# A change to a kernel

A Trainium2 kernel in raw Bass. Each change is traced through the code before it is run; then its result is given, and at the end why.

## The inputs

From the reference program:

~~~python
D_MODEL = 1024
BATCH = 1
SEQ = 256
DEPTH = 1
D_MIX = D_MODEL
HEAD_DIM = 64
SB_HEADS = 8
SB_WIDTH = SB_HEADS * HEAD_DIM
SG_HEADS = 8
SG_WIDTH = SG_HEADS * HEAD_DIM
D_IN = 3 * SB_WIDTH + 2 * SG_WIDTH
CHUNK = 128
Q_BLOCK = 128
N_GROUPS = 4
EXPERTS_PER_GROUP = 8
TOP_K = 2
D_EXPERT = 512
EPS = 1e-6
DA_HEADS = 4
DA_DIM = 64
NSA_HEADS = 8
NSA_GROUPS = 2
NSA_DIM = 64
NSA_CMP_BLOCK = 32
NSA_SEL_BLOCK = 64
NSA_TOPN = 16
NSA_WINDOW = 512
NSA_CMP_HIDDEN = 256
MEM_LEN = 256
CA_HEADS = 4
CA_DIM = 128
PEER_HEADS = 8
PEER_NKEYS = 128
PEER_EXPERTS = PEER_NKEYS * PEER_NKEYS
PEER_DKEY = 256
PEER_TOPK = 16
PEER_CHUNK = 128
DA_QK = DA_HEADS * 2 * DA_DIM
DA_V = DA_HEADS * 2 * DA_DIM
NSA_Q = NSA_HEADS * NSA_DIM
NSA_KV = 6 * NSA_GROUPS * NSA_DIM
NSA_G = NSA_HEADS * 3
IN_SIZES = (DA_QK, DA_QK, DA_V, NSA_Q, NSA_KV, NSA_G, D_MODEL, D_MODEL)
IN_TOTAL = DA_QK * 2 + DA_V + NSA_Q + NSA_KV + NSA_G + 2 * D_MODEL
_drawn_inputs = setup_inputs
def setup_inputs(seed=0):
    out = dict(first_inputs(seed))
    for name, value in second_inputs(seed + 1).items():
        if name != "x":
            out[name + "_2"] = value
    return out
def setup_inputs(seed=0):
    import zlib
    import numpy as np
    out = dict(_drawn_inputs(seed))
    spreads = {}
    factors = {'sg_norm_g': 4.612,
     'b_spatial': 3.265,
     'sb_out_norm_g': 3.105,
     'sg_out_norm_g': 3.976,
     'ffn_norm_g': 2.678,
     'b_router_group': 4.22,
     'b_router_expert': 4.327,
     'norm_mix_2': 4.17,
     'diff_subln_2': 5.756,
     'nsa_cmp_pos_2': 3.514,
     'nsa_ck_w1_2': 2.689,
     'nsa_ck_w2_2': 2.679,
     'norm_cross_2': 8.0,
     'norm_mem_2': 8.0,
     'norm_ffn_2': 45.961,
     'norm_final_2': 8.027}
    for name, (base, spread) in spreads.items():
        noise = np.random.default_rng([zlib.crc32(name.encode()), seed]).standard_normal(out[name].shape)
        drawn = base * np.exp(spread * noise) if base else spread * noise
        out[name] = __import__('jax').numpy.asarray(drawn.astype(out[name].dtype))
    for name, factor in factors.items():
        out[name] = (out[name] * factor).astype(out[name].dtype)
    return out
~~~

## The kernel

This version passes the check below. Parts that the changes do not touch are left out, as marked.

~~~python
from contextlib import ExitStack
import concourse.bass as bass
from concourse import mybir
F32 = mybir.dt.float32
F32R = mybir.dt.float32r
U32 = mybir.dt.uint32
ALU = mybir.AluOpType
ACT = mybir.ActivationFunctionType
AX = mybir.AxisListType.X
EPS = 1e-6
SLOTS = 64
LOWS_BEFORE_SUB = 45
TURN, TAKE = 50, 52
D = 1024
NC_CONST = dict(ident=128, tri=128, neg=128, m01=128, negu=128, neg1=128, one=128, dist=384, cmpb=128, cmpv=16,
# ... lines 16 to 24 left out
    def up(self, name):
        assert self.names[self.count] == name, (self.names[self.count], name)
        self.count += 1
        return self.sem, 1
    def at(self, name):
        return self.sem, self.value[name]
# ... lines 31 to 35 left out
    def up(self):
        self.count += 1
        return self.sem, 1
    def at(self):
        return self.sem, self.count
class Bump:
    def __init__(self, t, lo, hi):
        self.t, self.at, self.hi = t, lo, hi
# ... lines 44 to 50 left out
def program(nc, x, const, small, rows, w_in, w_sp, w_out, w_r, w_gate, w_up, w_down, mem, w_in2, ck1, ck2,
            w_a, w_b, w_out2, w_cq, w_ckv, w_co, w_pq, subk, peer_u, peer_v, fin2, out):
    with ExitStack() as ctx:
# ... lines 54 to 58 left out
        def rounded(name, over, at, n):
            return nc.alloc_sbuf_tensor_at(name, [128, n], F32R, offset=place[over] + 4 * at)
        def sem(name):
            return ctx.enter_context(nc.semaphore(name))
        AR = sb("AR", [128, 8 * 4096])
        Wk = sb("Wk", [128, 9216])
# ... lines 65 to 71 left out
        WMt = sb("WM", [128, 256], F32R)
# ... lines 73 to 82 left out
        ident = co["ident"]
        H = Hs[:, :].rearrange("p (t d) -> p t d", t=2)
        XS = XSs[:, :].rearrange("p (t d) -> p t d", t=2)
        XZ = AR[:, 7 * 4096:7 * 4096 + 2048].rearrange("p (t d) -> p t d", t=2)
        NT = NTs[:, :].rearrange("p (c t) -> p c t", c=8)
        WR = Wk[:, 8900:9188].rearrange("p (c n) -> p c n", c=8)
        HI = [rounded(f"HI{i}", "AR", (4 + i) * 4096, 4096) for i in range(2)]
        LO = [rounded(f"LO{i}", "AR", i * 4096, 4096) for i in range(4)]
        XHt, XLt = rounded("XH", "XSs", 0, 2048), rounded("XL", "NTs", 0, 2048)
        X2 = tuple(v[:, :].rearrange("p (c t) -> p c t", c=8) for v in (XHt, XLt))
        def P(b, n=1):
            return PSt[:, b * 512:(b + n) * 512]
        def bc(ap, shape):
            return ap.broadcast_to(shape)
# ... lines 97 to 100 left out
        loads, ring_uses = {}, [0] * 7
        ring = [sem(f"ring{i}") for i in range(7)]
        def piece(name, src, slot, half=None):
            ring_uses[slot] += 1
# ... lines 105 to 111 stand in the diff
            piece(f"ed{ex}", w_down[ex].rearrange("(h p c) n -> p h (c n)", h=2, c=2), (3 * ex + 4) % 7)
        for n, (name, src, half) in enumerate((
                ("b0", w_in2[0], 0), ("b1", w_in2[1], 1), ("b2", w_in2[2], 0), ("b3", w_in2[3], 1), ("b4", w_in2[4], 0),
                ("b5", w_in2[5], 1), ("ck0", ck1[0], None), ("ck1", ck1[1], None), ("b6", w_in2[6], 0), ("b7", w_in2[7], 1),
# ... lines 116 to 118 left out
            piece(name, src, n % 4, half)
        load_order = list(loads)
        def arrived(name):
            return loads[name][3]
        def raw(name):
            s = loads[name][1]
            return AR[:, s * 4096:s * 4096 + 4096] if s < 6 else Wk[:, 4800:8896]
        def load_piece(sp, name, behind=2):
            i = load_order.index(name)
            if i >= behind:
                sp.wait_ge(*arrived(load_order[i - behind]))
            src, dst = loads[name][0], raw(name)
            to = dst.rearrange("p (a n) -> p a n", a=src.shape[1]) if len(src.shape) == 3 else dst
            sp.dma_start(to, src).then_inc(*(arrived(name)[0], 16))
# ... lines 133 to 144 left out
        def mm(pe, o, l, r, start, stop):
            return pe.matmul(o, l, r, start=start, stop=stop, skip_group_check=True)
        wm_set = sem("wm_set")
        def spare(pe, b, n):
            for _ in range(n):
                mm(pe, P(b)[:, 0:256], WMt[:, 0:128], WMt[:, :], True, True)
        def tr(pe, o, i, n=128):
            return pe.transpose(o, i, ident[0:n, 0:n])
# ... lines 153 to 168 left out
        def tokens(pe, name, X, o, tt, lows=None, xlows=None, tag=None, ncol=512):
# ... lines 170 to 182 left out
        def turn_pe(pe, src, steps, name):
            for c in range(8):
                for tt in range(2):
                    o = P(c // 2)[:, (c % 2) * 256 + tt * 128:(c % 2) * 256 + tt * 128 + 128]
                    t = tr(pe, o, src[:, tt, c::8])
# ... lines 188 to 197 left out
        def turn_dve(dve, X, gain, highs, steps, tag):
            for c in range(8):
                if c % 2 == 0:
                    dve.wait_ge(*highs.at(f"{tag}{c + 1}"))
                dve.scalar_tensor_tensor(X[1][:, c, :], chunk(c), 1.0 if gain is None else gain[:, c:c + 1],
                                         X[0][:, c, :].bitcast(F32), ALU.mult, ALU.subtract).then_inc(*steps.up(f"{tag}{c}"))
        def mean(dve, ss, width):
            return dve.tensor_scalar(ss, ss, 1.0 / width, EPS, ALU.mult, ALU.add)
        def square_sum(act, src, junk, ss):
            return act.activation(junk, src, ACT.Square, accum_out=ss)
        def square_sum_dve(dve, src, junk, ss):
            return dve.tensor_tensor_reduce(junk, src, src, 1.0, 0.0, ALU.mult, ALU.add, ss)
        def scaled(dve, o, i, s):
            return dve.tensor_scalar(o, i, s, None, ALU.mult)
# ... lines 212 to 221 left out
        ld_x, ld_id, ld_sm, ld_co, ld_rw, ld_wr, ld_ws = (sem(f"ld_{n}") for n in ("x", "id", "sm", "co", "rw", "wr", "ws"))
        a_pe = Steps(sem("a_pe"), [*split_steps("turn"), *fours("q"), *fours("k"), "z0", "z1", "z2", *twos("v"), *twos("g"), *twos("u"),
                                   "sum0", "sum1", "sum2", "space", "pv", *split_steps("turn2"), "r00", "r01", "r10", "r11"])
        a_act = Steps(sem("a_act"), ["sq", "xs0", "in0.0", "in0.1", "in0.2", *eights("x"), "in0.3", *split_steps("in1"), *fours("q"),
                                     *split_steps("in2"), *fours("k"), *split_steps("in4"), "abs", "exp", "ln0", "ln1", "ln2",
                                     *twos("v"), *split_steps("in3"), *twos("g"), "sqv", *split_steps("out0"), *twos("u"),
                                     "e0", "e1", "e2", *split_steps("out1"), "sqm", *eights("m")])
        a_dve = Steps(sem("a_dve"), ["ss", "mean", "xs1", "in0.0", "in0.1", *eights("x"), "in0.2", "in0.3", *split_steps("in1"),
                                     *split_steps("in2"), *split_steps("in4"), "sp0", "sp0m", "sp1", "sp2", "sp2m",
                                     *split_steps("in3"), *split_steps("out0"), "meanv", "vg", "min0", "min2",
                                     "mx0", "mx0u", "mx1", "mx1u", *split_steps("out1"), "meanm", "ms", *eights("m"),
                                     "r00", "r01", "r10", "r11"])
        a_pool = Steps(sem("a_pool"), ["ws"])
        wk = Bump(Wk, 0, 9200)
        w2 = Bump(AR, 6 * 4096, 8 * 4096)
# ... lines 237 to 245 left out
        def mixers_sp(sp):
            sp.dma_start(H, x.rearrange("(t p) d -> p t d", p=128)).then_inc(ld_x, 16)
            sp.dma_start(CO[:, 0:128], const[:, 0:128]).then_inc(ld_id, 16)
            sp.dma_start(SM[:, :], small).then_inc(ld_sm, 16)
            load_piece(sp, "in0")
            sp.dma_start(CO[:, 128:], const[:, 128:]).then_inc(ld_co, 16)
            sp.dma_start(RW[:, 0:1536], rows).then_inc(ld_rw, 16)
            sp.dma_start(WR, w_r.rearrange("p (c n) -> p c n", c=8)).then_inc(ld_wr, 16)
            sp.dma_start(WS, w_sp.rearrange("p (h t) -> p h t", h=8)).then_inc(ld_ws, 16)
            load_piece(sp, "in1")
            load_piece(sp, "in2")
# ... lines 257 to 269 stand in the diff
            pe.wait_ge(*a_act.at("xs0"))
            pe.wait_ge(*a_dve.at("xs1"))
            turn_pe(pe, XZ, a_pe, "turn")
            for m in range(4):
                if m >= 2:
                    pe.wait_ge(*a_act.at(f"q{m - 2}"))
                turned(pe, "in0", X2, P(m % 2)[:, 0:256], m, *((a_dve, a_dve, "x") if m == 0 else ())).then_inc(*a_pe.up(f"q{m}"))
            for m in range(4):
                if m >= 2:
                    pe.wait_ge(*a_act.at(f"k{m - 2}"))
                turned(pe, "in1", X2, P(2 + m % 2)[:, 0:256], m, *((a_dve,) if m == 0 else ())).then_inc(*a_pe.up(f"k{m}"))
            pe.wait_ge(*a_act.at("k3"))
            for b, (kt, qt) in enumerate(blocks):
# ... lines 283 to 286 left out
                t.then_inc(*a_pe.up(f"z{b}"))
            for name, tag, before in (("in2", "v", None), ("in4", "g", "v"), ("in3", "u", "g")):
                for tt in range(2):
                    if before:
                        pe.wait_ge(*a_act.at(f"{before}{tt}"))
                    tokens(pe, name, X2, P(6 + tt), tt, *((a_dve,) if tt == 0 else ())).then_inc(*a_pe.up(f"{tag}{tt}"))
            pe.wait_ge(ld_co, 16)
            pe.wait_ge(*a_dve.at("sp2m"))
            for b in range(3):
# ... lines 296 to 299 left out
                t.then_inc(*a_pe.up(f"sum{b}"))
            pe.wait_ge(*a_pool.at("ws"))
            pe.wait_ge(*a_dve.at("vg"))
            pe.wait_ge(*a_act.at("u1"))
# ... lines 304 to 306 left out
            t.then_inc(*a_pe.up("space"))
# ... lines 308 to 315 left out
            t.then_inc(*a_pe.up("pv"))
            spare(pe, 3, 16)
            pe.wait_ge(*a_dve.at("meanm"))
            spare(pe, 3, 24)
            pe.wait_ge(*a_dve.at("ms"))
            turn_pe(pe, MX, a_pe, "turn2")
            for j in range(2):
                for tt in range(2):
                    tokens(pe, f"out{j}", X2, P(4 + 2 * j + tt), tt, *((a_dve,) if tt == 0 else ()),
                           *((a_dve, "m") if j + tt == 0 else ())).then_inc(*a_pe.up(f"r{j}{tt}"))
        def mixers_act(act):
# ... lines 327 to 332 left out
            turn_act(act, X2, sm["g_attn"], a_act, "x", a_pe, "turn")
            high_quarters(act, "in0", a_act, range(3, 4))
            high_quarters(act, "in1", a_act)
            for m in range(4):
                act.wait_ge(*a_pe.at(f"q{m}"))
                act.activation(aq[:, m, :], P(m % 2)[:, 0:256], ACT.Copy, scale=0.125).then_inc(*a_act.up(f"q{m}"))
            high_quarters(act, "in2", a_act)
            for m in range(4):
                act.wait_ge(*a_pe.at(f"k{m}"))
                act.activation(ak[:, m, :], P(2 + m % 2)[:, 0:256], ACT.Copy, scale=1.0).then_inc(*a_act.up(f"k{m}"))
            high_quarters(act, "in4", a_act)
            for b in range(3):
                act.wait_ge(*a_pe.at(f"z{b}"))
# ... lines 346 to 356 left out
            for tt in range(2):
                act.wait_ge(*a_pe.at(f"v{tt}"))
                act.activation(AV[:, tt, :], P(6 + tt), ACT.Copy).then_inc(*a_act.up(f"v{tt}"))
            high_quarters(act, "in3", a_act)
            for tt in range(2):
                act.wait_ge(*a_pe.at(f"g{tt}"))
                act.activation(VG[:, tt, :], P(6 + tt), ACT.Gelu_apprx_tanh).then_inc(*a_act.up(f"g{tt}"))
            act.wait_ge(*a_act.at("g1"))
# ... lines 365 to 367 left out
            act.wait_ge(*a_pe.at("g1"))
            high_quarters(act, "out0", a_act)
            for tt in range(2):
                act.wait_ge(*a_pe.at(f"u{tt}"))
                act.activation(U1[:, tt, :], P(6 + tt), ACT.Gelu_apprx_tanh).then_inc(*a_act.up(f"u{tt}"))
            for b in range(3):
                l = T1[:, b * 1024:(b + 1) * 1024]
                if b == 1:
                    act.wait_ge(*a_pe.at("sum1"))
# ... lines 377 to 380 left out
            high_quarters(act, "out1", a_act)
            for tt in range(2):
                act.wait_ge(*a_pe.at("pv"))
                square_sum(act, P(tt), SPL[:, 1024 * tt:1024 * tt + 512], ST[:, 8 + tt:9 + tt])
                act.wait_ge(*a_dve.at("mx1u"))
                t = square_sum(act, MX[:, tt, 512:1024], SPL[:, 1024 * tt + 512:1024 * tt + 1024], ST[:, 10 + tt:11 + tt])
# ... lines 387 to 396 stand in the diff
            dve.wait_ge(*a_dve.at("ss"))
            mean(dve, ST[:, 0:2], D).then_inc(*a_dve.up("mean"))
            dve.wait_ge(*rms.at("x"))
            scaled(dve, XZ[:, 1, :], H[:, 1, :], ST[:, 1:2]).then_inc(*a_dve.up("xs1"))
# ... lines 401 to 407 left out
            for b, (kt, qt) in enumerate(blocks):
# ... lines 409 to 412 left out
                if kt == qt:
                    v = s.rearrange("p (h t) -> p h t", h=8)
                    dve.wait_ge(*a_dve.at(f"sp{b}"))
                    dve.tensor_tensor(v, v, bc(co["m01"].unsqueeze(1), [128, 8, 128]), ALU.mult).then_inc(*a_dve.up(f"sp{b}m"))
            for name in ("in3", "out0"):
# ... lines 418 to 422 left out
            for tt in range(2):
                t = dve.scalar_tensor_tensor(VG[:, tt, :], VG[:, tt, :], ST[:, 4 + tt:5 + tt], rw["sg"], ALU.mult, ALU.mult)
            t.then_inc(*a_dve.up("vg"))
            for b in (0, 2):
                v, zv = (t.rearrange("p (h t) -> p h t", h=8) for t in (T1[:, b * 1024:(b + 1) * 1024], P(2 * b, 2)))
                dve.wait_ge(*a_pe.at(f"sum{b}"))
                dve.tensor_tensor(v, zv, bc(co["neg"].unsqueeze(1), [128, 8, 128]), ALU.min).then_inc(*a_dve.up(f"min{b}"))
            dve.wait_ge(*a_pe.at("space"))
            dve.wait_ge(*a_act.at("u1"))
            for c in range(2):
                o = P(6, 2).rearrange("p (h c d) -> p h c d", h=8, c=2)[:, :, c, :]
                v, u = (t[:, c, a:].rearrange("p (h d) -> p h d", h=8) for t, a in ((MX, 512), (U1, 0)))
                dve.tensor_tensor(v, o, bc(sm["bsp"].unsqueeze(2), [128, 8, 64]), ALU.add).then_inc(*a_dve.up(f"mx{c}"))
                dve.wait_ge(*a_dve.at(f"mx{c}"))
                dve.tensor_tensor(v, v, u, ALU.mult).then_inc(*a_dve.up(f"mx{c}u"))
            low_quarters(dve, "out1", a_act, a_dve)
# ... lines 439 to 446 left out
            for j in range(2):
                for tt in range(2):
                    h = H[:, tt, j * 512:(j + 1) * 512]
                    dve.wait_ge(*a_pe.at(f"r{j}{tt}"))
                    dve.tensor_tensor(h, P(4 + 2 * j + tt), h, ALU.add).then_inc(*a_dve.up(f"r{j}{tt}"))
        def mixers_pool(pool):
# ... lines 453 to 456 left out
            pool.tensor_tensor(WS, WS, bc(co["tri"].unsqueeze(1), [128, 8, 128]), ALU.mult).then_inc(*a_pool.up("ws"))
# ... lines 458 to 465 left out
        m_dve_names = ["ss", "mean", "xs", *eights("nt"), *both(first), *both(second), *both(third), "rank0", "rank1",
                       "pg0.0", "pg0.1", *eights("x0."), "rest0", "rest1", "most", "flag"]
        for ex in range(32):
            g, k4 = ex // 4, ex % 4
# ... lines 470 to 476 stand in the diff
        m_dve_names += ["r00", "r01", "r10", "r11", "ss2", "mean2", "normed"]
        m_pe, m_act, m_dve = Steps(sem("m_pe"), m_pe_names), Steps(sem("m_act"), m_act_names), Steps(sem("m_dve"), m_dve_names)
        m_pool = Steps(sem("m_pool"), ["xl"])
        f_pe, f_act, f_dve = sem("f_pe"), sem("f_act"), sem("f_dve")
        f_ld = [sem(f"f_ld{i}") for i in range(3)]
        wk = Bump(Wk, 0, 4800)
        w2 = Bump(AR, 6 * 4096, 8 * 4096)
        XGH = rounded("XGH", "AR", 6 * 4096 + 6144, 2048)
        halves = tuple(v[:, :].rearrange("p (t d) -> p t d", t=2) for v in (XGH, XHt))
# ... lines 486 to 493 left out
        CB = wk(64, "p (t n) -> p t n", t=2)
        SL = wk(64, "p (t n) -> p t n", t=2)
        sc = wk(16, "p (k t) -> p k t", t=2)
        RK = wk(64, "p (t n) -> p t n", t=2)
# ... lines 498 to 505 stand in the diff
        YH = rounded("YH", "Wk", wk.at, 1024)[:, :].rearrange("p (b n) -> p b n", b=2)
        wk(1024)
        SLOT_GATE = wk(2)
        SG = w2(512, "p (b n) -> p b n", b=2)
        HM = w2(512, "p (b n) -> p b n", b=2)
# ... lines 511 to 523 stand in the diff
            load_piece(sp, "b1")
        def gather_pe(pe, g, s):
            b = g % 2
            o = P(7 if g else 4 + s).rearrange("p (c n) -> p c n", c=2)
# ... lines 528 to 534 stand in the diff
            pe.wait_ge(*m_dve.at("mean"))
            spare(pe, 3, 16)
            pe.wait_ge(*m_dve.at("xs"))
            for pair in range(4):
# ... lines 539 to 544 left out
            spare(pe, 6, 8)
# ... lines 546 to 549 left out
            spare(pe, 6, 12)
            pe.wait_ge(*m_dve.at("gone1"))
            spare(pe, 6, 14)
            pe.wait_ge(*m_dve.at("eone1"))
            spare(pe, 6, 10)
# ... lines 555 to 560 left out
            spare(pe, 3, 10)
# ... lines 562 to 565 left out
            spare(pe, 3, 8)
# ... lines 567 to 575 left out
                        t = mm(pe, P(2 * tt + j), to, YL[r, b, :], False, ex == 31)
                t.then_inc(*m_pe.up(f"add{ex}"))
            def gate_of_slots(ex):
                g, k4 = ex // 4, ex % 4
# ... lines 580 to 588 stand in the diff
                G = P(4 + b)
                wg, wu = (raw(f"{n}{ex}").rearrange("p (c n) -> p c n", c=8) for n in ("eg", "eu"))
                wd = raw(f"ed{ex}").rearrange("p (h c n) -> p h c n", h=2, c=2)
                xg = XG[:, g % 2, :, k4 * 64:k4 * 64 + 64]
                if k4 == 0:
                    pe.wait_ge(*m_dve.at(f"x{g}.7"))
                for w, z, name, step in ((wg, 0, f"eg{ex}", f"gate{ex}"), (wu, 256, f"eu{ex}", f"up{ex}")):
                    pe.wait_ge(*arrived(name))
                    for c in range(8):
                        for j in range(2):
                            t = mm(pe, G[64 * j:64 * j + 64, z:z + 256], xg[:, c, :], w[:, c, 256 * j:256 * j + 256], c == 0, c == 7)
                    t.then_inc(*m_pe.up(step))
                if ex:
                    add(ex - 1)
                gate_of_slots(ex)
                pe.wait_ge(*m_dve.at(f"h{ex}"))
# ... lines 605 to 613 stand in the diff
                        pe.wait_ge(*m_dve.at(f"pg{g + 1}.1"))
                        pe.wait_ge(*m_dve.at(f"x{g}.7"))
                    else:
                        pe.wait_ge(*m_dve.at(f"x{g + 1}.{2 * k4 - 1}"))
# ... lines 618 to 623 stand in the diff
                    for j in range(2):
                        t = mm(pe, P(6)[64 * j:64 * j + 64, :], ht[:, c // 2, c % 2, :], wd[:, c // 2, c % 2, 512 * j:512 * j + 512],
                               c == 0, c == 3)
                t.then_inc(*m_pe.up(f"y{ex}"))
            add(31)
        def experts_act(act):
            act.wait_ge(*a_dve.at("r11"))
            square_sum(act, H[:, 0, :], XS[:, 0, :], ST[:, 0:1]).then_inc(*m_act.up("sq"))
            act.wait_ge(*m_dve.at("xs"))
            act.activation(XGH[:, :], XSs[:, :], ACT.Copy).then_inc(*m_act.up("xh"))
            for tt in range(2):
                act.wait_ge(*m_dve.at(f"gneg{tt}"))
                act.activation(G8[:, tt, 0:4], LG[:, tt, 0:4], ACT.Exp, bias=sc[:, 0, tt:tt + 1],
                               accum_out=sc[:, 1, tt:tt + 1]).then_inc(*m_act.up(f"gexp{tt}"))
            for tt in range(2):
                act.wait_ge(*m_dve.at(f"eneg{tt}"))
                act.activation(M8[:, 0, tt, 0:2], M8[:, 1, tt, 0:2], ACT.Exp, bias=sc[:, 3, tt:tt + 1],
                               accum_out=sc[:, 4, tt:tt + 1]).then_inc(*m_act.up(f"eexp{tt}"))
            for ex in range(32):
                b, G = ex % 2, P(4 + ex % 2)
# ... lines 644 to 647 left out
                act.activation(SG[:, b, :], G[:, 0:256], ACT.Silu).then_inc(*m_act.up(f"silu{ex}"))
                act.wait_ge(*m_pe.at(f"turned{ex}"))
                act.activation(HP[:, b, :], G[:, 0:256], ACT.Copy).then_inc(*m_act.up(f"hp{ex}"))
# ... lines 651 to 653 left out
                act.activation(YH[:, b, :], P(6), ACT.Copy, scale=SLOT_GATE[:, b:b + 1]).then_inc(*m_act.up(f"ysh{ex}"))
            high_quarters(act, "b1", b_act)
        def route_dve(dve):
            steps = {
# ... lines 658 to 663 left out
                "ghot": lambda tt: dve.tensor_scalar(OG[:, tt, :], io[:, 0:4], XF[:, 0, tt, 0:1], None, ALU.is_equal),
                "gneg": lambda tt: scaled(dve, sc[:, 0, tt:tt + 1], M8[:, 0, tt, 0:1], -1.0),
                "gone": lambda tt: dve.reciprocal(sc[:, 2, tt:tt + 1], sc[:, 1, tt:tt + 1]),
                "masked": lambda tt: dve.tensor_tensor(EX[:, tt, :].rearrange("p (g n) -> p g n", g=4),
                                                       LG[:, tt, 4:36].rearrange("p (g n) -> p g n", g=4),
                                                       bc(OG[:, tt, :].unsqueeze(2), [128, 4, 8]), ALU.mult),
# ... lines 670 to 675 left out
                "share": lambda tt: dve.tensor_scalar(M8[:, 0, tt, 0:2], M8[:, 0, tt, 0:2], sc[:, 5, tt:tt + 1], sc[:, 2, tt:tt + 1],
                                                      ALU.mult, ALU.mult),
                "hot0": lambda tt: dve.tensor_scalar(OE[:, 0, tt, :], io[:, 0:8], XF[:, 1, tt, 0:1], None, ALU.is_equal),
                "hot1": lambda tt: dve.tensor_scalar(OE[:, 1, tt, :], io[:, 0:8], XF[:, 1, tt, 1:2], None, ALU.is_equal),
                "hots": lambda tt: dve.tensor_tensor(EX[:, tt, 0:8], OE[:, 0, tt, :], OE[:, 1, tt, :], ALU.add),
                "chosen": lambda tt: dve.tensor_tensor(SL[:, tt, :].rearrange("p (g n) -> p g n", g=4),
                                                       bc(EX[:, tt, 0:8].unsqueeze(1), [128, 4, 8]),
                                                       bc(OG[:, tt, :].unsqueeze(2), [128, 4, 8]), ALU.mult),
# ... lines 684 to 686 left out
                "gates": lambda tt: dve.tensor_tensor(CB[:, tt, :].rearrange("p (g n) -> p g n", g=4),
                                                      bc(EX[:, tt, 0:8].unsqueeze(1), [128, 4, 8]),
                                                      bc(OG[:, tt, :].unsqueeze(2), [128, 4, 8]), ALU.mult),
            }
            order = [*first, *second, *third]
            for k, name in enumerate(order):
                for tt in range(2):
                    if name == "logit":
                        dve.wait_ge(*m_pe.at(f"logit{tt}"))
                    elif name == "gone":
                        dve.wait_ge(*m_act.at(f"gexp{tt}"))
                    elif name == "eone":
                        dve.wait_ge(*m_act.at(f"eexp{tt}"))
                    else:
                        dve.wait_ge(*m_dve.at(f"{order[k - 1]}{tt}"))
# ... lines 702 to 711 stand in the diff
            dve.wait_ge(*m_pe.at(f"gather{g}.{s}"))
            for k in range(2):
                c = 2 * s + k
                scaled(dve, XG[:, g % 2, c, :], o[:, k, :], sm["g_ffn"][:, c:c + 1]).then_inc(*m_dve.up(f"x{g}.{c}"))
        def experts_dve(dve):
            dve.wait_ge(*a_dve.at("r11"))
            square_sum_dve(dve, H[:, 1, :], XS[:, 1, :], ST[:, 1:2]).then_inc(*m_dve.up("ss"))
            dve.wait_ge(*m_act.at("sq"))
# ... lines 720 to 732 left out
            dve.scalar_tensor_tensor(rkf, slf, -1000.0, P(0)[:, 0:64], ALU.mult, ALU.add).then_inc(*m_dve.up("rank0"))
# ... lines 734 to 741 left out
            dve.tensor_tensor(crf, crf, cbf, ALU.mult).then_inc(*m_dve.up("rest1"))
# ... lines 743 to 745 left out
            for ex in range(32):
                g, k4, b = ex // 4, ex % 4, ex % 2
                if k4 == 0 and g < 7:
# ... lines 749 to 758 stand in the diff
                    gathered_dve(dve, g + 1, k4)
                if ex == 31:
                    low_quarters(dve, "b0", b_act, b_dve, range(2, 4))
                dve.wait_ge(*m_act.at(f"ysh{ex}"))
                dve.scalar_tensor_tensor(YL[:, b, :], P(6), SLOT_GATE[:, b:b + 1], YH[:, b, :].bitcast(F32), ALU.mult,
# ... lines 764 to 769 left out
        def experts_pool(pool):
            rstd_pool(pool, m_dve.at("mean"), "ffn", 0, 2)
            pool.wait_ge(*m_act.at("xh"))
            pool.wait_ge(*m_pe.at("turn3"))
            pool.tensor_tensor(XHt[:, :], XSs[:, :], XGH[:, :].bitcast(F32), ALU.subtract).then_inc(*m_pool.up("xl"))
        rest_at = Bump(AR, 6 * 4096, 8 * 4096)
# ... lines 776 to 778 left out
        rest_places = [AR[:, 2 * 4096:3 * 4096], AR[:, 3 * 4096:4 * 4096], Wk[:, 4800:8896]]
# ... lines 780 to 783 left out
        def rest_sp(sp):
            with overflowed(sp):
                sp.wait_ge(*m_pe.at("add31"))
                for ex in range(32):
                    for k, (src, c) in enumerate(((w_gate[ex], 8), (w_up[ex], 8), (w_down[ex], 4))):
                        if ex:
                            sp.wait_ge(f_pe, 10 * (ex - 1) + (3, 4, 10)[k])
                        sp.dma_start(rest_places[k], src.rearrange("(p c) n -> p (c n)", c=c)).then_inc(f_ld[k], 16)
                sp.wait_ge(f_dve, 68)
        def rest_pe(pe):
            with overflowed(pe):
                pe.wait_ge(*m_dve.at("r11"))
# ... lines 796 to 829 left out
        def rest_dve(dve):
            with overflowed(dve):
                for ex in range(32):
                    for tt in range(2):
                        dve.wait_ge(f_act, 4 * ex + tt + 1)
                        dve.wait_ge(f_pe, 10 * ex + 2 * tt + 2)
                        dve.scalar_tensor_tensor(RHM[:, tt, :], RSG[:, tt, :], CR[:, tt, ex:ex + 1], P(5 + 2 * tt), ALU.mult,
                                                 ALU.mult).then_inc(f_dve, 1)
                dve.wait_ge(f_pe, 320)
                dve.wait_ge(*m_dve.at("r11"))
# ... lines 840 to 844 left out
        def first_end_act(act):
            act.wait_ge(*m_dve.at("r11"))
            square_sum(act, H[:, 0, :], XS[:, 0, :], ST[:, 0:1]).then_inc(*m_act.up("sq2"))
        def first_end_dve(dve):
            dve.wait_ge(*m_dve.at("r11"))
            square_sum_dve(dve, H[:, 1, :], XS[:, 1, :], ST[:, 1:2]).then_inc(*m_dve.up("ss2"))
            dve.wait_ge(*m_act.at("sq2"))
# ... lines 852 to 854 left out
            for tt in range(2):
                t = dve.scalar_tensor_tensor(H[:, tt, :], H[:, tt, :], ST[:, tt:tt + 1], rw["fin1"], ALU.mult, ALU.mult)
# ... lines 857 to 923 left out
        wk = Bump(Wk, 0, 9200)
        w2 = Bump(AR, 6 * 4096, 8 * 4096)
# ... lines 926 to 953 left out
        MX2 = tuple(rounded(n, "AR", at, 2048)[:, :].rearrange("p (c t) -> p c t", c=8)
                    for n, at in (("MH", 6 * 4096), ("ML", 6 * 4096 + 2048)))
        junk = AR[:, 6 * 4096:6 * 4096 + 2048].rearrange("p (t d) -> p t d", t=2)
        ld_mem = sem("ld_mem")
        def mixers2_sp(sp):
            for name, step in (("b2", m_pe.at("up30")), ("b3", m_pe.at("y30"))):
                sp.wait_ge(*step)
                load_piece(sp, name)
            sp.wait_ge(*m_dve.at("normed"))
            sp.dma_start(MM, mem.rearrange("(t p) d -> p t d", p=128)).then_inc(ld_mem, 16)
            for name, step in (("b4", b_pe.at("q3")), ("b5", b_pe.at("k3")),
# ... lines 965 to 967 left out
                sp.wait_ge(*step)
                load_piece(sp, name)
# ... lines 970 to 976 left out
        def mixers2_pe(pe):
            pe.wait_ge(*m_dve.at("r11"))
            spare(pe, 5, 12)
            pe.wait_ge(*m_dve.at("mean2"))
            spare(pe, 5, 20)
            pe.wait_ge(*m_dve.at("normed"))
            spare(pe, 5, 12)
            pe.wait_ge(*b_dve.at("mean"))
            spare(pe, 5, 14)
# ... lines 986 to 1005 left out
            def piece_pe(i):
# ... lines 1007 to 1033 left out
                elif i == 7:
                    pe.wait_ge(*b_act.at("vc"))
                    vcb = bc(VC.rearrange("p (g d) -> p g d", g=2).unsqueeze(2), [8, 2, 4, 64])
# ... lines 1037 to 1070 left out
            for n in range(27):
# ... lines 1072 to 1077 left out
                if n < FIRST_GATE:
                    spare(pe, 3, 10)
# ... lines 1080 to 1113 left out
                if n < FIRST_GATE:
                    spare(pe, 3, 10)
# ... lines 1116 to 1231 left out
        def mixers2_dve(dve):
# ... lines 1233 to 1242 left out
            for i in range(2):
                t = dve.tensor_tensor_reduce(S4[:, i, 0:64], lam[:, 128 * i:128 * i + 64], lam[:, 128 * i + 64:128 * i + 128], 1.0, 0.0,
                                             ALU.mult, ALU.add, lm[:, i:i + 1])
# ... lines 1246 to 1251 left out
            def piece_dve(i):
                if i == 0:
                    dve.wait_ge(*b_act.at("kv3"))
                    dve.tensor_tensor(KP[:, 0:16, :], kV[:, 0:2, :].rearrange("p g (c l) -> p (g c) l", l=32),
                                      bc(sm["pos"].unsqueeze(1), [128, 16, 32]), ALU.add).then_inc(*b_dve.up("tk"))
# ... lines 1257 to 1259 left out
                elif i == 8:
                    dve.wait_ge(*b_pe.at("spread"))
                    dve.tensor_tensor(BDV, P(6)[0:64, :], co["bd"][0:64, :], ALU.mult).then_inc(*b_dve.up("bd"))
                elif i == 10:
# ... lines 1264 to 1272 left out
                    dve.tensor_tensor(scf, scf, bc(csf[0].unsqueeze(2), [128, 16, 8]), ALU.subtract).then_inc(*b_dve.up("csub"))
                elif i == 12:
# ... lines 1275 to 1280 left out
                    dve.tensor_tensor(csf[3], csf[2], GT.rearrange("p t (h j) -> p (t h) j", j=3)[:, :, 0], ALU.mult).then_inc(
                        *b_dve.up("cgate"))
                elif i == 13:
                    for tt in range(2):
                        dve.tensor_tensor(SC[:, tt, :, :], SC[:, tt, :, :],
                                          bc(co["cmpv"][:, tt * 8:tt * 8 + 8].unsqueeze(1), [128, 8, 8]), ALU.mult).then_inc(
                            *b_dve.up(f"cval{tt}"))
                    dve.wait_ge(*b_dve.at("cval1"))
                    dve.tensor_tensor(scf, scf, bc(csf[3].unsqueeze(2), [128, 16, 8]), ALU.mult).then_inc(*b_dve.up("cw"))
            def weights(n):
                if n < 8:
# ... lines 1292 to 1300 left out
                    for tt, cs in tiles:
                        t = dve.scalar_tensor_tensor(S4[:, n % 4, cs], S4[:, n % 4, cs], den[:, n, tt:tt + 1], S4[:, (n + 1) % 4, cs],
                                                     ALU.mult, ALU.add)
                    t.then_inc(*b_dve.up(f"w{n}"))
                else:
# ... lines 1306 to 1310 left out
                    dve.tensor_tensor(den[:, n, :], den[:, n, :], GT[:, :, h * 3 + 1 + j], ALU.mult).then_inc(*b_dve.up(f"den{n}"))
# ... lines 1312 to 1315 left out
            for n in range(27):
# ... lines 1317 to 1319 left out
                if n < 24:
# ... lines 1321 to 1328 left out
                    dve.scalar_tensor_tensor(s, co["dist"], slope, P(n % 2)[:, 0:384], ALU.mult, ALU.add).then_inc(*b_dve.up(f"dist{n}"))
# ... lines 1330 to 1338 left out
                elif n == 14:
                    dve.wait_ge(*rms.at("o"))
                    for tt in range(2):
                        v, o = (t.rearrange("p (h d) -> p h d", h=4) for t in (OA[:, tt, :], P(4 + tt)))
                        t = dve.tensor_tensor(v, o, bc(ST[:, 16 + 4 * tt:20 + 4 * tt].unsqueeze(2), [128, 4, 128]), ALU.mult)
                    t.then_inc(*b_dve.up("oa"))
                elif n == 16:
                    dve.wait_ge(*b_pe.at("oturn"))
                    for c in range(4):
                        t = dve.tensor_scalar(OAT[:, c, :], P(4 + c // 2)[:, (c % 2) * 256:(c % 2) * 256 + 256], sm["g_sub"], 0.8,
                                              ALU.mult, ALU.mult)
# ... lines 1350 to 1361 left out
            def branches(tt):
                dve.wait_ge(*b_act.at(f"sig{tt}1"))
                for j in range(2):
                    cs = slice(j * 512, j * 512 + 512)
                    dve.wait_ge(*b_pe.at(f"a{tt}{j}"))
                    dve.tensor_tensor(SGA[:, tt, cs], SGA[:, tt, cs], P(4 + j), ALU.mult).then_inc(*b_dve.up(f"sa{tt}{j}"))
                    dve.wait_ge(*b_pe.at(f"b{tt}{j}"))
                    dve.tensor_tensor(SGB[:, tt, cs], SGB[:, tt, cs], P(6 + j), ALU.mult).then_inc(*b_dve.up(f"sb{tt}{j}"))
# ... lines 1370 to 1383 left out
        c_pe = Steps(sem("c_pe"), [*fours("k"), *split_steps("turnx"), "r00", "r01", "r10", "r11", *twos("v"), *split_steps("turnz"), *fours("q"), "score",
# ... lines 1385 to 1388 left out
        c_dve = Steps(sem("c_dve"), [*eights("x"), *split_steps("o21"), "r00", "r01", *split_steps("kv1"),
                                     "r10", "r11", "ssz", "meanz", "zs", *split_steps("cq"), *eights("z"),
                                     "max", "negmax", "den", "soft", *split_steps("pq0"), *split_steps("pq1"),
                                     "w00", "w01", "w10", "w11"])
        wk = Bump(Wk, 0, 9200)
# ... lines 1394 to 1398 left out
        w2 = Bump(AR, 6 * 4096, 8 * 4096)
# ... lines 1400 to 1402 left out
        def cross_sp(sp):
            for name, step in (("o21", b_pe.at("b11")), ("kv1", b_pe.at("b11")), ("cq", c_pe.at("k3")), ("co", c_pe.at("r01")),
                               ("pq0", c_pe.at("r11")), ("pq1", c_pe.at("v1"))):
                sp.wait_ge(*step)
                load_piece(sp, name)
        def cross_pe(pe):
# ... lines 1409 to 1413 left out
            pe.wait_ge(*c_act.at("k3"))
# ... lines 1415 to 1422 left out
            pe.wait_ge(*c_act.at("v1"))
            turn_pe(pe, XZ, c_pe, "turnz")
            for m in range(4):
                pe.wait_ge(*(c_act.at(f"q{m - 2}") if m >= 2 else c_dve.at("r11")))
# ... lines 1427 to 1433 left out
            spare(pe, 7, 16)
            pe.wait_ge(*c_dve.at("negmax"))
            spare(pe, 7, 28)
            pe.wait_ge(*c_act.at("soft"))
            spare(pe, 7, 8)
# ... lines 1439 to 1460 left out
        def cross_act(act):
# ... lines 1462 to 1466 left out
            act.wait_ge(*c_pe.at("r01"))
            high_quarters(act, "kv1", c_act)
            act.wait_ge(*c_dve.at("r11"))
# ... lines 1470 to 1493 left out
        def cross_dve(dve):
# ... lines 1495 to 1504 left out
            dve.wait_ge(*c_dve.at("r11"))
# ... lines 1506 to 1551 left out
        RAW = Wk[:, 0:5120].rearrange("p (b n) -> p b n", b=5)
# ... lines 1553 to 1560 left out
        wk = Bump(Wk, 8192, 9216)
# ... lines 1562 to 1572 left out
        gs = b1(32, "p (k a) -> p k a", k=2)
        S = w2(4096, "p (a n) -> p a n", a=32)
# ... lines 1575 to 1584 left out
        def peer_sp(sp):
            for name, step in (("pq2", c_pe.at("q3")), ("pq3", c_pe.at("w11"))):
                sp.wait_ge(*step)
# ... lines 1588 to 1723 left out
        def peer_dve(dve):
# ... lines 1725 to 1790 left out
            dve.tensor_tensor(BG, BS, bc(BS[:, :, 0:1], [128, 16, 16]), ALU.subtract).then_inc(*p_dve.up("sub"))
# ... lines 1792 to 1794 left out
            dve.tensor_reduce(gs[:, 0, :], BG, AX, ALU.add).then_inc(*own.up())
            dve.wait_ge(*own.at())
            dve.reciprocal(gs[:, 1, :], gs[:, 0, :]).then_inc(*own.up())
            dve.wait_ge(*own.at())
            dve.tensor_tensor(BG, BG, bc(gs[:, 1, :].unsqueeze(2), [128, 16, 16]), ALU.mult).then_inc(*p_dve.up("gates"))
# ... lines 1800 to 1850 left out
            def up(i):
                o = P(4 + i % 4)[:, 0:256]
                pe.wait_ge(t_low, i + 1)
                if i < 4:
                    pe.wait_ge(*p_act.at(f"key{12 + i}"))
                else:
                    pe.wait_ge(gelu_done, i - 3)
                for c in range(8):
                    cs = slice(c * 128, c * 128 + 128)
                    t = three(pe, o, TH[:, i % 3, cs], TL[:, i % 5, cs], XH[:, c, :], XL[:, c, :], c == 0, c == 7)
                t.then_inc(did, 1)
# ... lines 1862 to 1958 left out
        def dense_pool(pool):
# ... lines 1960 to 1966 left out
            for j in range(128):
                pool.wait_ge(g_in[j % 7], 16 * (j // 7 + 1))
                pool.tensor_tensor(GL[j % 7], GL[j % 7], C[:, :, j], ALU.mult).then_inc(gated, 1)
# ... lines 1970 to 2107 left out
~~~

## The check

Each version is built for the chip and then run in the instruction-level simulator with its race detector on. The run must end, and the outputs must be finite and agree with the reference within bounds. A version can fail by a data race, a semaphore race, a deadlock, NaN or inf, wrong values, a read of memory that it has not written, or a refusal by the build. The simulator fills memory that was never written with NaN and refuses most reads of bytes that still belong to an earlier tile.

## Change 1, to the kernel above

~~~diff
--- before.py
+++ after.py
@@ -105,7 +105,7 @@
             loads[name] = (src, slot, half, (ring[slot], 16 * ring_uses[slot]))
         for n, (name, src) in enumerate((("in0", w_in[0]), ("in1", w_in[1]), ("in2", w_in[2]), ("in4", w_in[4]),
                                          ("in3", w_in[3]), ("out0", w_out[0]), ("out1", w_out[1]))):
-            piece(name, src, n % 4, n % 2)
+            piece(name, src, (2, 3, 0, 1, 2, 0, 1)[n], (n + 1) % 2)
         for ex in range(32):
             piece(f"eg{ex}", rows8(w_gate[ex]), (3 * ex + 2) % 7)
             piece(f"eu{ex}", rows8(w_up[ex]), (3 * ex + 3) % 7)
@@ -257,13 +257,13 @@
             load_piece(sp, "in4")
             sp.wait_ge(*a_pe.at("q3"))
             load_piece(sp, "in3")
-            sp.wait_ge(*a_pe.at("k3"))
-            load_piece(sp, "out0")
-            sp.wait_ge(*a_pe.at("v1"))
-            load_piece(sp, "out1")
+            for name, step in (("eu0", "k3"), ("out0", "v1"), ("out1", "g1"), ("eg0", "u1"), ("eu1", "turn2.3"), ("ed0", "r01"),
+                               ("ed1", "r01"), ("eg1", "r11"), ("eg2", "r11")):
+                sp.wait_ge(*a_pe.at(step))
+                load_piece(sp, name, 2 if name in ("out0", "out1") else len(load_order))
         def mixers_pe(pe):
             pe.wait_ge(wm_set, 1)
-            spare(pe, 6, 36)
+            spare(pe, 6, 20)
             pe.wait_ge(*a_dve.at("mean"))
             spare(pe, 6, 16)
             pe.wait_ge(ld_id, 16)
@@ -387,10 +387,12 @@
             t.then_inc(*a_act.up("sqm"))
             turn_act(act, X2, sm["g_mix"], a_act, "m", a_pe, "turn2")
         def mixers_dve(dve):
-            zeros = AR[:, 6 * 4096:6 * 4096 + 256]
+            zeros = AR[:, 6 * 4096:6 * 4096 + 128]
             dve.memset(zeros, 0.0).then_inc(*own.up())
             dve.wait_ge(*own.at())
-            dve.tensor_copy(WMt[:, :], zeros).then_inc(wm_set, 1)
+            dve.tensor_copy(WMt[:, 128:256], zeros)
+            dve.wait_ge(ld_id, 16)
+            dve.tensor_copy(WMt[:, 0:128], ident).then_inc(wm_set, 1)
             dve.wait_ge(ld_x, 16)
             square_sum_dve(dve, H[:, 1, :], XS[:, 1, :], ST[:, 1:2]).then_inc(*a_dve.up("ss"))
             dve.wait_ge(*a_act.at("sq"))
@@ -470,7 +472,7 @@
             m_pe_names += [f"gate{ex}", f"up{ex}", *([f"add{ex - 1}"] if ex else []), f"gsum{ex}", f"turned{ex}",
                            *([f"gather{g + 1}.{k4}"] if g < 7 else []), f"y{ex}"]
             m_act_names += [f"silu{ex}", f"hp{ex}", f"ysh{ex}"]
-            m_dve_names += [*([f"pg{g + 1}.0", f"pg{g + 1}.1"] if k4 == 0 and g < 7 else []), f"gs{ex}", f"h{ex}", f"hr{ex}",
+            m_dve_names += [*([f"pg{g + 1}.0", f"pg{g + 1}.1"] if k4 == 0 and g < 7 else []), f"h{ex}", f"gs{ex}", f"hr{ex}",
                             *([f"x{g + 1}.{2 * k4}", f"x{g + 1}.{2 * k4 + 1}"] if g < 7 else []), f"ys{ex}"]
         m_pe_names.append("add31")
         m_act_names += ["sq2"]
@@ -498,8 +500,9 @@
         CR = wk(64, "p (t n) -> p t n", t=2)
         rkf, crf, slf, cbf = (v.rearrange("p t n -> p (t n)") for v in (RK, CR, SL, CB))
         XG = w2(4096, "p (b c n) -> p b c n", b=2, c=8)
-        PG = rounded("PG", "Wk", wk.at, 1024)[:, :].rearrange("p (b t n) -> p b t n", b=2, t=2)
-        wk(1024)
+        PG = rounded("PG", "Wk", wk.at, 2048)[:, :].rearrange("p (b t e d s) -> p b t e d s", b=2, t=2, e=4, d=2)
+        wk(2048)
+        twice = lambda v: v.rearrange("p d s -> p (d s)")
         HP = wk(512, "p (b n) -> p b n", b=2)
         PT2 = rounded("PT2", "Wk", wk.at, 512)[:, :].rearrange("p (b n) -> p b n", b=2)
         wk(512)
@@ -511,13 +514,12 @@
         YL = rounded("YL", "AR", w2.at, 1024)[:, :].rearrange("p (b n) -> p b n", b=2)
         io = co["iota"]
         def experts_sp(sp):
-            sp.wait_ge(*a_pe.at("r11"))
-            for ex in range(32):
+            for ex in range(2, 32):
                 for k, name in enumerate((f"eg{ex}", f"eu{ex}", f"ed{ex}")):
                     j = 3 * ex + k - 7
                     if j >= 0:
                         sp.wait_ge(*m_pe.at(f"{('gate', 'up', 'y')[j % 3]}{j // 3}"))
-                    load_piece(sp, name, 3)
+                        load_piece(sp, name, 3)
             sp.wait_ge(*m_pe.at("y29"))
             load_piece(sp, "b0")
             sp.wait_ge(*m_pe.at("gate30"))
@@ -528,7 +530,7 @@
             for k in range(2):
                 for n in range(4):
                     tt = n // 2
-                    t = mm(pe, o[:, k, :], halves[n % 2][:, tt, (2 * s + k) * 128:(2 * s + k) * 128 + 128], PG[:, b, tt, :], n == 0, n == 3)
+                    t = mm(pe, o[:, k, :], halves[n % 2][:, tt, (2 * s + k) * 128:(2 * s + k) * 128 + 128], PG[:, b, tt, :, 0, :], n == 0, n == 3)
             t.then_inc(*m_pe.up(f"gather{g}.{s}"))
         def experts_pe(pe):
             spare(pe, 3, 12)
@@ -580,9 +582,7 @@
                 if ex:
                     pe.wait_ge(*m_dve.at(f"hr{ex - 1}"))
                 for tt in range(2):
-                    pg = PG[:, g % 2, tt, k4 * 64:k4 * 64 + 64].bitcast(F32)
-                    for j in range(2):
-                        t = mm(pe, P(5 - ex % 2)[64 * j:64 * j + 64, 0:1], pg, CB[:, tt, ex:ex + 1], tt == 0, tt == 1)
+                    t = mm(pe, P(5 - ex % 2)[:, 0:1], twice(PG[:, g % 2, tt, k4]).bitcast(F32), CB[:, tt, ex:ex + 1], tt == 0, tt == 1)
                 t.then_inc(*m_pe.up(f"gsum{ex}"))
             for ex in range(32):
                 g, k4, b = ex // 4, ex % 4, ex % 2
@@ -605,9 +605,7 @@
                 for c in range(2):
                     tr(pe, G[:, c * 128:c * 128 + 128], HM[:, b, c::2])
                 for tt in range(2):
-                    pg = PG[:, g % 2, tt, k4 * 64:k4 * 64 + 64].bitcast(F32)
-                    for j in range(2):
-                        t = mm(pe, G[64 * j:64 * j + 64, 256 + tt * 128:384 + tt * 128], pg, ident, True, True)
+                    t = mm(pe, G[:, 256 + tt * 128:384 + tt * 128], twice(PG[:, g % 2, tt, k4]), WMt[:, 0:128], True, True)
                 t.then_inc(*m_pe.up(f"turned{ex}"))
                 if g < 7:
                     if k4 == 0:
@@ -618,6 +616,7 @@
                     gather_pe(pe, g + 1, k4)
                 ht = HP[:, b, :].rearrange("p (c h s) -> p h c s", c=2, h=2)
                 pe.wait_ge(*m_act.at(f"hp{ex}"))
+                pe.wait_ge(*m_dve.at(f"gs{ex}"))
                 pe.wait_ge(*arrived(f"ed{ex}"))
                 pe.wait_ge(*m_dve.at(f"ys{ex - 1}" if ex else "x0.7"))
                 for c in range(4):
@@ -702,10 +701,10 @@
                     steps[name](tt).then_inc(*m_dve.up(f"{name}{tt}"))
         def places_dve(dve, g):
             b = g % 2
-            slot = bc(io[:, 0:64].unsqueeze(1), [128, 4, 64])
-            for tt in range(2):
-                pg = PG[:, b, tt, :].rearrange("p (e s) -> p e s", e=4)
-                dve.tensor_tensor(pg, slot, bc(RK[:, tt, 4 * g:4 * g + 4].unsqueeze(2), [128, 4, 64]), ALU.is_equal).then_inc(
+            slot = bc(io[:, 0:64].unsqueeze(1).unsqueeze(1), [128, 4, 2, 64])
+            for tt in range(2):
+                own_slot = bc(RK[:, tt, 4 * g:4 * g + 4].unsqueeze(2).unsqueeze(3), [128, 4, 2, 64])
+                dve.tensor_tensor(PG[:, b, tt], slot, own_slot, ALU.is_equal).then_inc(
                     *m_dve.up(f"pg{g}.{tt}"))
         def gathered_dve(dve, g, s):
             o = P(7 if g else 4 + s).rearrange("p (c n) -> p c n", c=2)
@@ -749,10 +748,10 @@
                     places_dve(dve, g + 1)
                 if ex == 31:
                     low_quarters(dve, "b0", b_act, b_dve, range(2))
+                dve.wait_ge(*m_act.at(f"silu{ex}"))
+                dve.tensor_tensor(HM[:, b, :], SG[:, b, :], P(4 + b)[:, 256:512], ALU.mult).then_inc(*m_dve.up(f"h{ex}"))
                 dve.wait_ge(*m_pe.at(f"gsum{ex}"))
                 dve.tensor_copy(SLOT_GATE[:, b:b + 1], P(5 - b)[:, 0:1]).then_inc(*m_dve.up(f"gs{ex}"))
-                dve.wait_ge(*m_act.at(f"silu{ex}"))
-                dve.tensor_tensor(HM[:, b, :], SG[:, b, :], P(4 + b)[:, 256:512], ALU.mult).then_inc(*m_dve.up(f"h{ex}"))
                 dve.wait_ge(*m_act.at(f"hp{ex}"))
                 dve.tensor_copy(PT2[:, b, :], P(4 + b)[:, 256:512]).then_inc(*m_dve.up(f"hr{ex}"))
                 if g < 7:
~~~

### Trace

**Step 1. The diff, hunk by hunk.**
- Pieces: in0, in1, in2, in4, in3, out0, out1 move to slots 2, 3, 0, 1, 2, 0, 1, with halves 1, 0, 1, 0, 1, 0, 1.
- `mixers_sp`: out0 and out1 load later. Seven expert pieces are prefetched (eu0, eg0, eu1, ed0, ed1, eg1, eg2). The first `spare` drops to 20.
- `mixers_dve`: WMt columns 0:128 become the identity, after `ld_id`.
- `m_dve_names`: `h` comes before `gs`.
- PG doubles to 2048 floats with a duplicate dim `d`, and `twice` is added.
- `experts_sp`: the loop starts at ex 2 and `load_piece` moves under `j >= 0`.
- `gather_pe`, `gate_of_slots` and the `turned` matmuls take the new PG views.
- PE waits `gs{ex}` before `y{ex}`.
- `places_dve` writes four-dim PG. The DVE order becomes h, gs, hr.

**Step 2. Slots and their last readers.** Expert slots from `(3*ex+2)%7` and its siblings are eg0 2, eu0 3, ed0 4, eg1 5, eu1 6, ed1 0, eg2 1.
- in3 enters slot 2 after q3, the last matmul on in0.
- eu0 enters slot 3 after k3, the last on in1.
- out0 enters slot 0 after v1, the last on in2.
- out1 enters slot 1 after g1, the last on in4.
- eg0 enters slot 2 after u1, the last on in3.
- ed1 enters slot 0 after r01, the last on out0.
- eg2 enters slot 1 after r11, the last on out1.

Every low part lies in `LO[0..3]`, and every mixer slot is at most 3.

**Step 3. Do ed0 and eg1 overwrite a high part still being read?** `HI[i]` sits at slot 4+i. out0 has n=5, so half (5+1)%2=0, giving slot 4, last read at r01. ed0 waits "r01". out1 has half 1, slot 5, last read at r11, and eg1 waits "r11". With the old parity ed0 would have landed on out1's highs, so the flip matters. Reuse among mixer pieces still alternates. in2 reuses in0's HI[1] after ACT has waited q3, in4 reuses HI[0] after k3, in3 uses HI[1] after v1, out0 HI[0] after g1, and out1 HI[1] after u1. Each of those waits is printed in `mixers_act`.

**Step 4. eu1 in Wk 4800:8896 during the mixers.** The mixer bump covers Wk up to 9200, so live tiles may be there. The wait is `a_pe.at("turn2.3")`, the last of the four turn2 steps if `split_steps` gives four, as "in0.0" to "in0.3" suggest. MX is read for the last time by that transpose. T1, VG, U1 and the square-sum scratch are consumed before "ms", which PE waits before turn2. Afterwards the printed code touches PSUM, X2 (over XSs and NTs), H and the weights. WR starts at 8900, above 8896. The placement lines are left out, but no printed reader of mixer temporaries remains.

**Step 5. Ring semaphores.** In piece order slot 2 counts in0 16, in3 32, eg0 48. Slot 0 counts in2 16, out0 32, ed1 48. Slot 1 counts in4, out1, eg2, and slot 3 counts in1, eu0. The issue order keeps that order on every ring. Each later DMA waits for a PE step that used the earlier piece, so the earlier 16 had arrived and no two DMAs on a ring are in flight together. out0 with behind 2 waits in4, and out1 waits in3. The value `len(load_order)` makes `i >= behind` false, so the prefetches have no such wait.

**Step 6. `experts_sp` by hand.** ex=2: eg2 has j=-1, no load, already prefetched. eu2 has j=0, waits gate0, goes to slot 2 (eg0's), behind eu1. ed2 has j=1, waits up0, goes to slot 3 (eu0's). eg3 has j=2, waits y0, goes to slot 4. Middle: ed3 has j=4, waits up1, goes to slot 6, which eu1 held. Last: ed31 has j=88, waits up29, slot 97%7=6; eu29 was (87+3)%7=6. Every piece is loaded exactly once.

**Step 7. Can the later loads deadlock?** out0 needs v1, and PE reaches v1 with in2 alone. out1 needs g1, which needs in4 only. PE's u steps need in3, loaded after q3. DVE treats in3 and then out0 before "vg". ACT makes out0's highs after g1, and PE reaches g1 and u1 without out0. No cycle appears.

**Step 8. WMt.** The two copies write disjoint columns, and `wm_set` sits on the second. The first has no increment of its own. VectorE is strict FIFO by the Trainium skill's TensorE page, and its VectorE page has the next op not start until the pipe empties when held. That page also warns about same-engine reads of fresh data, which concerns a read through SBUF on VectorE; here the reader is PE, behind the later copy's completion. The zeros are read only after `own`. The identity is read after `ld_id`, whose DMA is second in SP's order. Rounding 0 and 1 is exact. `spare` writes with start True, so nonzero output replaces values just as zeros did.

**Step 9. PG space and operands.** Printed bump entries are CB 64, SL 64, sc 16, RK 64, CR 64, PG 2048, HP 512, PT2 512, YH 1024, SLOT_GATE 2, which is 4370 of 4800 floats, or 17480 of 19200 bytes. The hidden entries have 430 floats. The visible indices imply LG 72, EX 64, OG 8, G8 16, M8 32, XF 32, OE 32, about 256, so roughly 4626. It fits as far as can be formed.

`tensor_tensor` gets [128,4,2,64] on three operands: three free dims each, within the 3-D patterns of the scalar-operand page. One PG[b,tt] holds 4·2·64=512 floats.

**Step 10. PE views.** The gather moving operand is [128,4,64] with step 128 per expert: 256 columns into `o[:, k, :]`. Element count agrees. `twice(PG[:, g%2, tt, k4])` is 128 contiguous columns, slots 0..63 twice. The `gsum` output therefore fills partitions 0..127 with the same two halves as before. In `turned`, both operands are F32R, the output is 128 columns at 256 or 384, and the values are 0 or 1. The result equals the old pair of half-height matmuls.

**Step 11. h before gs.** h reads P(4+b) after silu. Formerly gsum also stood before it, and gsum follows up{ex}. Is `silu` behind up? ACT's wait is left out. But silu reads the same bank that up writes, so in the passing version it must wait for up. Next, PE's wait on h no longer implies gs. Between them PE writes P(4+b) and, for gathers, bank 7, not P(5-b). The next writer of P(5-b) is gate{ex+1}, and the new `pe.wait_ge(*m_dve.at(f"gs{ex}"))` stands before y{ex}, ahead of it. ACT's ysh needs y{ex}, so SLOT_GATE is ready too. Its column b was last read by ysh{ex-2} and ys{ex-2}, and DVE's wait on gsum{ex} covers both, since PE issues gsum{ex} after its wait on ys{ex-1}. At ex=31 there is no gather and the same wait covers it.

**Step 12. PG reuse and circular waits.** At ex=4g DVE writes PG[(g+1)%2], last read by gsum and turned of 4g-1. DVE has passed hp{4g-1}, which follows turned. DVE's gs waits gsum{ex}, issued by PE before its h wait, so no loop forms. Issue order h, gs, hr matches the names.

**Step 13. Weighing.** No fault was followed to a failure. The riskiest new access is the prefetch of ed0 over HI[0] while out1 is still multiplying. The flipped half `(n + 1) % 2` with the wait on "r01" closes it. Remaining doubt lies in the unprinted mixer placements, the hidden bump entries and ACT's hidden wait. The forecast is that the version passes.

Verdict before the run: it passes the check (chance of passing: 82 in 100).

### Result

The version passed the check. It also gave the right result on a Trainium2 chip.

## Why change 1 passed

A near version failed with a data race:

~~~text
RaceCondition: Single-core race (core 0)
READ(Wk) without proper synchronization with prior op WRITE(Wk) which is DVE instruction #157, but this READ is only synchronized with DVE instructions through #156.
Prior Instruction I-18171 : DVE TensorCopy wait:S[m_pe]>=14 out=[dt.float32@Wk_set+4640:[[9216, 128], [1, 1]]] in=[dt.float32@PS_set+2560:[[4096, 128], [1, 1]]]  update:S[m_dve]++1
Current Instruction I-15206 : ACT Activation wait:S[m_pe]>=17 out=[dt.float32r@YH_60_set:[[1024, 128], [1, 512]]] in=[dt.float32@PS_set+3072:[[4096, 128], [1, 512]], 0, dt.float32@Wk_set+4640:[[9216, 128], [1, 1]], 0] func=ActivationFunctionType.Copy  update:S[m_act]++1
~~~

From that version to this one:

~~~diff
--- before.py
+++ after.py
@@ -593,6 +593,4 @@
                 if k4 == 0:
                     pe.wait_ge(*m_dve.at(f"x{g}.7"))
-                if ex:
-                    pe.wait_ge(*m_dve.at(f"gs{ex - 1}"))
                 for w, z, name, step in ((wg, 0, f"eg{ex}", f"gate{ex}"), (wu, 256, f"eu{ex}", f"up{ex}")):
                     pe.wait_ge(*arrived(name))
@@ -619,4 +617,5 @@
                 ht = HP[:, b, :].rearrange("p (c h s) -> p h c s", c=2, h=2)
                 pe.wait_ge(*m_act.at(f"hp{ex}"))
+                pe.wait_ge(*m_dve.at(f"gs{ex}"))
                 pe.wait_ge(*arrived(f"ed{ex}"))
                 pe.wait_ge(*m_dve.at(f"ys{ex - 1}" if ex else "x0.7"))
~~~

The place most likely to break is `SLOT_GATE[:, b:b + 1]`. The change moves `gs{ex}` behind `h{ex}` on DVE. Before it, gs came first, so PE's wait on `h{ex}` also covered gs, and y{ex} carried that to ACT. After it, h covers nothing later. ACT scales by `SLOT_GATE` in `ysh{ex}`, ordered only behind PE's y. The added `pe.wait_ge(*m_dve.at(f"gs{ex}"))` before the y matmuls restores the chain gs, y, ysh.

The near version waited on `gs{ex - 1}` only before the next expert's gate matmuls. That protects the bank `P(5 - b)`, not the SBUF read. Its message names the pair. The DVE TensorCopy waiting `S[m_pe]>=14` writes `Wk_set+4640` from `PS_set+2560`, which is bank 5, column 0. The ACT Activation waiting `S[m_pe]>=17` reads that word while synchronised with DVE only through #156. Counting names from gsum0 at 14, turned0 is 15, gather1.0 is 16 and y0 is 17, so these are gs0 and ysh0. #156 is likely h0.

The rule comes from the message: a read on another engine of what DVE wrote needs a wait chain (or a barrier) reaching the write itself or a later DVE compute instruction or drain, and reaching the DVE instruction before it is not enough. The moved wait still precedes gate{ex+1}, so the bank stays covered.

The trace in hindsight. The forecast was right. Step 11 decided it: it saw that "PE's wait on h no longer implies gs" and closed both uses, the bank and `SLOT_GATE`, with the new wait before y. ACT's wait on y{ex} is left out there; the near message shows it, `S[m_pe]>=17`.

Step 9's "roughly 4626" was a guess over hidden entries. Its printed sum of 4370 recounts; the message puts `SLOT_GATE` column 0 at 4640, so the bump ends at 4642, under 4800. Step 13 named ed0 over HI[0] as riskiest, and step 3 closes that correctly, but the near run broke at gs.

Step 4 rested on unprinted mixer placements. The pass settles that doubt for the simulator, and the chip gave the right result.

To carry over. When two steps on one engine swap order, list every consumer, on other engines or on the same one, that was covered only through the later step's wait, including SBUF readers two hops away. Check that a wait on the moved step stands before each of them, not merely before the next reuse of its source bank.
